# A change to a kernel

A Trainium2 kernel in raw Bass. Each change is traced through the code before it is run; then its result is given, and at the end why.

## The inputs

From the reference program:

~~~python
D_MODEL = 1024
BATCH = 1
SEQ = 256
DEPTH = 1
DEC_BATCH = 8
DEC_SEQ = 1
PAST_LEN = 2048
PAGE_SIZE = 128
GDN_HEADS = 4
GDN_DK = 128
GDN_DV = 128
CONV_WIDTH = 4
GDN_CHUNK = 64
MLA_HEADS = 4
MLA_NOPE = 128
MLA_ROPE = 64
MLA_V = 128
MLA_Q_RANK = 384
MLA_KV_RANK = 256
ROPE_THETA = 10000.0
Q_BLOCK = 128
MLA_SCALE = (MLA_NOPE + MLA_ROPE) ** -0.5
MEM_TOKENS = 256
X_HEADS = 4
X_HEAD_DIM = D_MODEL // X_HEADS
N_EXPERTS = 32
TOP_K = 4
D_FF = D_MODEL
SWIGLU_LIMIT = 7.0
SWIGLU_ALPHA = 1.702
NORM_EPS = 1e-6
GDN_QK_W = GDN_HEADS * GDN_DK
GDN_V_W = GDN_HEADS * GDN_DV
CONV_CH = 2 * GDN_QK_W + GDN_V_W
MLA_OUT_W = MLA_HEADS * MLA_V
MIX_WIDTH = GDN_V_W + MLA_OUT_W
IN_SPLITS = (CONV_CH, GDN_V_W, GDN_HEADS, GDN_HEADS, MLA_Q_RANK, MLA_KV_RANK, MLA_ROPE)
IN_COLS = CONV_CH + GDN_V_W + 2 * GDN_HEADS + MLA_Q_RANK + MLA_KV_RANK + MLA_ROPE
kernel_name = 'hybrid_gdn_mla_xmem_moe_step'
~~~

The reference program's inputs, by name, type and shape:

~~~text
x_prompt: float32 [1, 256, 1024]
x_sample: float32 [8, 1, 1024]
state_gdn: float32 [1, 8, 4, 128, 128]
state_conv: float32 [1, 8, 3, 1536]
cache_latent: float32 [160, 1, 128, 256]
cache_krope: float32 [160, 1, 128, 64]
page_table: int32 [8, 16]
cache_mem_k: float32 [1, 8, 256, 4, 256]
cache_mem_v: float32 [1, 8, 256, 4, 256]
mem_prompt: float32 [1, 256, 1024]
norm_mix: float32 [1, 1024]
w_in: float32 [1, 1024, 2760]
conv_w: float32 [1, 4, 1536]
a_log: float32 [1, 4]
dt_bias: float32 [1, 4]
gdn_norm: float32 [1, 128]
q_norm: float32 [1, 384]
w_uq: float32 [1, 384, 4, 192]
kv_norm: float32 [1, 256]
w_uk: float32 [1, 256, 4, 128]
w_uv: float32 [1, 256, 4, 128]
w_out: float32 [1, 1024, 1024]
norm_x: float32 [1, 1024]
mem_norm: float32 [1, 1024]
w_xq: float32 [1, 1024, 1024]
w_xk: float32 [1, 1024, 1024]
w_xv: float32 [1, 1024, 1024]
w_xo: float32 [1, 1024, 1024]
norm_ffn: float32 [1, 1024]
w_router: float32 [1, 1024, 32]
b_router: float32 [1, 32]
w_e1: float32 [1, 32, 1024, 2048]
b_e1: float32 [1, 32, 2048]
w_e2: float32 [1, 32, 1024, 1024]
b_e2: float32 [1, 32, 1024]
norm_final: float32 [1024]
~~~

## The kernel

This version passes the check below. Parts that the changes do not touch are left out, as marked.

~~~python
import numpy as np
import concourse.bass as bass
from concourse import mybir
F32 = mybir.dt.float32
BF16 = mybir.dt.bfloat16
I32 = mybir.dt.int32
ALU = mybir.AluOpType
ACT = mybir.ActivationFunctionType
AX = mybir.AxisListType.X
P = 128
D = 1024
KD = D // P
SEQ, DEC = 256, 8
TOK = SEQ + DEC
NT = 3
ROWS = (P, P, DEC)
H = 4
CHUNK = 64
CONV = 1536
CB = CONV // P
# ... lines 21 to 30 left out
MEM = 256
# ... lines 32 to 36 left out
C_ID, C_ONE, C_TRI, C_BLK, C_LVL = 0, 128, 256, 384, 512
# ... lines 38 to 51 left out
V_CONV, V_MIX, V_MEM, V_X, V_FFN, V_Q, V_GDN, V_ALL = 0, 48, 56, 64, 72, 80, 83, 84
# ... lines 53 to 83 left out
        self.sem, self.n = sem, 0
    def link(self, eng, ins):
        self.n += 1
        ins.then_inc(self.sem, 1)
        eng.wait_ge(self.sem, self.n)
class Arena:
    def __init__(self, tensor, at):
        self.tensor, self.at = tensor, at
    def take(self, shape, dt=F32):
        n = int(np.prod(shape[1:])) * (2 if dt is BF16 else 4) // 4
        ap = self.tensor[0:shape[0], self.at:self.at + n]
        self.at += n
        assert self.at <= self.tensor.shape[1], self.at
        if dt is not F32:
            ap = ap.bitcast(dt)
        if len(shape) > 2:
            names = "abcd"[:len(shape) - 1]
            ap = ap.rearrange(f"p ({' '.join(names)}) -> p {' '.join(names)}", **{k: n for k, n in zip(names, shape[1:])})
        return ap
def rep(ap, shape):
    return ap.unsqueeze(len(ap.shape)).broadcast_to(shape)
def rep1(ap, shape):
    return ap.unsqueeze(1).broadcast_to(shape)
def cols(t):
    return slice(t * P, t * P + ROWS[t])
def build(nc, x_prompt, x_sample, state_gdn, state_conv, cache_latent, cache_krope, page_table,
# ... lines 110 to 115 left out
    def sem(name, lasting=False):
        s = nc.alloc_semaphore(name)
        if not lasting:
            recent.append(s)
        return s
# ... lines 121 to 127 left out
    vec = keep("vec", [P, V_ALL])
    res = keep("res", [P, NT, D])
    xnT = keep("xnT", [P, KD, TOK])
    arena = keep("arena", [P, ARENA])
    small = keep("small", [P, 64])
    ps = nc.alloc_psum_tensor("ps", [P, 8, 512], F32)
    def c_(at, n=P, rows=P):
        return cst[0:rows, at:at + n]
    ident = c_(C_ID)
    dve_chain, act_chain, pool_chain = (Chain(sem(n, True)) for n in ("dve_steps", "act_steps", "pool_steps"))
    stored = sem("outputs_stored", True)
    n_stored = [0]
    def store(eng, dst, src):
# ... lines 141 to 146 stand in the diff
    x_factors, row_made, row_moved = sem("input_factors"), sem("factor_row_made"), sem("factor_row_moved")
    w_in_loaded = [sem(f"w_in{k}_loaded") for k in range(KD)]
# ... lines 149 to 151 left out
    def norm_steps(tag, src, tiles, gain_at, ready, ready_at, at, dst=None, kept=None, banks=range(8)):
        squared, varied, rooted, scaled = (sem(f"{tag}_{n}") for n in ("squared", "varied", "rooted", "scaled"))
        turned, emptied = sem(f"{tag}_turned"), sem(f"{tag}_emptied")
# ... lines 155 to 159 left out
        def squares(act):
            act.wait_ge(ready, ready_at)
            for t in tiles:
                act_chain.link(act, nc.scalar.activation(junk[0:ROWS[t], :], src[0:ROWS[t], t, :], ACT.Square,
                                                        accum_out=small[0:ROWS[t], t:t + 1]))
            nc.scalar.copy(small[:, 3:4], small[:, 3:4]).then_inc(squared, 1)
            act.wait_ge(varied, 1)
            nc.scalar.activation(small[:, 4:4 + n], small[:, 4:4 + n], ACT.Sqrt).then_inc(rooted, 1)
# ... lines 168 to 172 left out
        def scale(dve, i):
            t, place = tiles[i], i % 2 if kept is None else i
            if i >= 2 and kept is None:
                dve.wait_ge(turned, 2 * (i - 1))
            nc.vector.tensor_scalar(xs[0:ROWS[t], place, :], src[0:ROWS[t], t, :], small[0:ROWS[t], 8 + t:9 + t], None, ALU.mult).then_inc(scaled, 1)
        def turn(pe, i):
            r, place = ROWS[tiles[i]], i % 2 if kept is None else i
            pe.wait_ge(scaled, i + 1)
            for j in range(2):
# ... lines 182 to 186 left out
                last.then_inc(turned, 1)
        def take_out(dve, i):
            r = ROWS[tiles[i]]
            for j in range(2):
                dve.wait_ge(turned, 2 * i + j + 1)
                nc.vector.tensor_tensor(dst[:, 4 * j:4 * j + 4, cols(tiles[i])],
                                        ps[:, banks[(2 * i + j) % nb], :].rearrange("p (k n) -> p k n", k=4)[:, :, 0:r],
                                        rep(vec[:, gain_at + 4 * j:gain_at + 4 * j + 4], [P, 4, r]), ALU.mult).then_inc(emptied, 1)
        return squares, factors, scale, turn, take_out, emptied
    def normed_transposed(tag, src, tiles, *rest_of, **named):
        squares, factors, scale, turn, take_out, _ = norm_steps(tag, src, tiles, *rest_of, **named)
# ... lines 198 to 214 left out
    qkv = heads.take([P, CB, TOK])
# ... lines 216 to 222 left out
    AT_SIG = heads.at
    sig = heads.take([P, CB, TOK])
# ... lines 225 to 230 stand in the diff
    st = keepers.take([P, DEC * H, P])
    otok = keepers.take([P, NT, H, P])
    S = keepers.take([P, H, P])
    gsb = keepers.take([P, 104])
    eg = keepers.take([P, 104])
    gw = keepers.take([P, 8, NT * H])
# ... lines 237 to 275 left out
    rk = keepers.take([P, NT, 2 * H])
# ... lines 277 to 297 left out
    qk_ready, v_ready = sem("conv_qk_ready"), sem("conv_v_ready")
# ... lines 299 to 311 left out
    ap = {n: sem("att_" + n) for n in ("scored", "max", "exp", "probs", "turned", "pt_ready", "out")}
# ... lines 313 to 325 left out
    for _ in range(2):
# ... lines 327 to 334 left out
    def load_sequence(pool, b):
        for slots, rows in ((lat_slots, lat_rows), (kr_slots, kr_rows)):
            pool.indirect_dma_start(slots[b % NSLOT].rearrange("p i n -> p (i n)"), None, rows,
# ... lines 338 to 340 left out
    G_CUM, G_TOT, G_CH, G_SMP, G_BSMP, G_LEFT = 0, 8, 16, 32, 64, 96
    slots = Arena(arena, AT_SLOTS)
# ... lines 343 to 351 stand in the diff
    g1 = {n: sem("gdn_" + n) for n in (
        "squared", "summed", "added", "rooted", "inverted", "neg_abs", "exp", "plus1", "ln", "gates", "sums", "sums_read",
        "exp_sums", "rows_exp", "rows_made", "rows_off", "row_min", "dec_exp", "betas", "betas_read", "turned", "turned_read",
        "products")}
    with nc.Block() as block:
        @block.sync
        def _(sp):
# ... lines 359 to 383 left out
            sp.wait_ge(stored, n_stored[0])
# ... lines 385 to 388 left out
            load_sequence(pool, 0)
# ... lines 390 to 397 stand in the diff
                    for k in range(4):
                        last = pe.transpose(ps[:, 2 * t + j, k * P:(k + 1) * P], res[:, t, (4 * j + k) * P:(4 * j + k + 1) * P], ident)
                    last.then_inc(x_turned, 1)
# ... lines 401 to 403 left out
            last.then_inc(x_turned, 1)
            pe.wait_ge(x_moved, 5)
            for k in range(KD):
                pe.wait_ge(w_in_loaded[k], 16)
                for c in range(FIRST):
                    last = pe.matmul(ps[:, c, 0:TOK], win[:, k, c * P:(c + 1) * P], xnT[:, k, :],
# ... lines 410 to 415 stand in the diff
                    for t in range(NT):
                        r = ROWS[t]
                        last = pe.matmul(ps[:, 7, cols(t)], small[0:r, 8 + t:9 + t].broadcast_to([r, P]), c_(C_ID, r, r), start=True, stop=True)
# ... lines 419 to 541 left out
            for h in range(H):
# ... lines 543 to 549 left out
                last.then_inc(ap["scored"], 1)
# ... lines 551 to 570 left out
            for h in range(H):
                pe.wait_ge(ap["probs"], h + 1)
                if h == 2:
# ... lines 574 to 576 left out
                    pe.matmul(ps[0:DEC, 3, 0:DEC * H], krT[:, SEQ:TOK], qrp[:, 0, :, 0:H], start=False, stop=True).then_inc(ml["snew"], 1)
# ... lines 578 to 581 left out
                last.then_inc(ap["turned"], 1)
            for h in range(H):
                pe.wait_ge(ap["pt_ready"], h + 1)
# ... lines 585 to 587 left out
                pe.matmul(ps[:, bank, P:SEQ], vtok[:, 1, h * P:(h + 1) * P], pT[:, h, SEQ:384], start=False, stop=True).then_inc(ap["out"], 1)
        @block.vector
        def _(dve):
            link = lambda ins: dve_chain.link(dve, ins)
            link(nc.vector.memset(small[:, :], 0.0))
# ... lines 593 to 601 stand in the diff
                    nc.vector.tensor_tensor(xnT[:, 4 * j:4 * j + 4, cols(t)], ps[:, 2 * t + j, :].rearrange("p (k n) -> p k n", k=4),
                                            rep(vec[:, V_MIX + 4 * j:V_MIX + 4 * j + 4], [P, 4, P]), ALU.mult).then_inc(x_moved, 1)
            dve.wait_ge(x_turned, 5)
            nc.vector.tensor_tensor(xnT[:, :, SEQ:TOK], ps[:, 4, 0:KD * DEC].rearrange("p (k n) -> p k n", k=KD),
                                    rep(vec[:, V_MIX:V_MIX + KD], [P, KD, DEC]), ALU.mult).then_inc(x_moved, 1)
            dve.wait_ge(x_rooted, 1)
            nc.vector.reciprocal(small[:, 8:8 + NT], small[:, 4:4 + NT]).then_inc(x_factors, 1)
# ... lines 609 to 614 stand in the diff
            dve.wait_ge(hist_turned, 1)
            nc.vector.tensor_copy(cs[:, :, :, 0:3], ps[:, 7, 0:CB * 24].rearrange("p (c b j) -> p c b j", c=CB, j=3)).then_inc(hist_moved, 1)
            for c in range(CB):
                dve.wait_ge(conv_proj, c + 1)
                nc.vector.tensor_tensor(cs[:, c, :, 3], ps[:, c % FIRST, SEQ:TOK], row[:, SEQ:TOK], ALU.mult)
# ... lines 620 to 641 left out
            nc.vector.tensor_tensor(qkv[:, 0:2 * H, :], qkv[:, 0:2 * H, :], sig[:, 0:2 * H, :], ALU.mult).then_inc(qk_ready, 1)
            nc.vector.tensor_tensor(qkv[:, 2 * H:CB, :], qkv[:, 2 * H:CB, :], sig[:, 2 * H:CB, :], ALU.mult).then_inc(v_ready, 1)
            dve.wait_ge(v_ready, 1)
# ... lines 645 to 740 left out
            for t in range(2):
                dve.wait_ge(g1["betas"], t + 1)
                nc.vector.tensor_tensor(LT[:, t], decT[:, t], ps[:, (6, 3)[t], :].rearrange("p (h n) -> p h n", h=H), ALU.mult).then_inc(g1["betas_read"], 1)
            for t in range(2):
                dve.wait_ge(g1["turned"], t + 1)
# ... lines 746 to 748 left out
                nc.vector.tensor_tensor(vb[:, t], vt, rep(gw[:, 7, 4 * t:4 * t + 4], [P, H, P]), ALU.mult).then_inc(g1["turned_read"], 1)
# ... lines 750 to 752 left out
            def negative_max(h):
                dve.wait_ge(ap["scored"], h + 1)
                for a in (0, SEQ):
                    nc.vector.tensor_tensor(sc[:, h, a:a + P], ps[:, SC_BANKS[h], a:a + P], c_(C_CAUS), ALU.add)
                link(nc.vector.tensor_copy(sc[:, h, P:SEQ], ps[:, SC_BANKS[h], P:SEQ]))
                m = mx[:, 2 * h:2 * h + 2]
                nc.vector.tensor_reduce(m[:, 0:1], sc[:, h, 0:P], AX, ALU.max)
                link(nc.vector.tensor_reduce(m[:, 1:2], sc[:, h, P:384], AX, ALU.max))
                nc.vector.tensor_scalar(m, m, -MLA_SCALE, None, ALU.mult).then_inc(ap["max"], 1)
            def scaled(h):
                dve.wait_ge(ap["exp"], h + 1)
# ... lines 764 to 766 left out
                nc.vector.tensor_scalar(sc[:, h, P:384], sc[:, h, P:384], total[:, 1:2], None, ALU.mult).then_inc(ap["probs"], 1)
# ... lines 768 to 777 left out
            nc.vector.tensor_tensor(snew, ps[0:DEC, 3, 0:DEC * H].rearrange("p (b h) -> p b h", b=DEC), rep(c_(C_ID, DEC, DEC), [DEC, DEC, H]), ALU.mult).then_inc(ml["snew_read"], 1)
# ... lines 779 to 789 stand in the diff
            act.dma_start(vrow[V_CONV:V_MIX, :], conv_w[0].rearrange("j (c p) -> (j c) p", p=P)).then_inc(vec_loaded, 16)
# ... lines 791 to 816 left out
            nc.scalar.activation(sig, qkv[:, :, :], ACT.Sigmoid).then_inc(sig_done, 1)
# ... lines 818 to 820 left out
            nc.scalar.activation(sq[:, :, :], qkv[:, 0:2 * H, :], ACT.Square).then_inc(g1["squared"], 1)
# ... lines 822 to 828 left out
            nc.scalar.activation(rk, rk, ACT.Sqrt).then_inc(g1["rooted"], 1)
# ... lines 830 to 860 left out
            def exps(h):
                act.wait_ge(ap["max"], h + 1)
                for i, (a, b) in enumerate(((0, P), (P, 384))):
                    n = 2 * h + i
                    last = nc.scalar.activation(sc[:, h, a:b], sc[:, h, a:b], ACT.Exp, bias=mx[:, n:n + 1], scale=MLA_SCALE,
                                                accum_out=small[:, 38 + n:39 + n])
                last.then_inc(ap["exp"], 1)
# ... lines 868 to 884 left out
    def sampled_pe(pe, k):
# ... lines 886 to 899 left out
        def score():
            sb, sm_ = (k - 1) // 4, (k - 1) % 4
            pe.wait_ge(sa["even_moved"], 2 * k)
            pe.wait_ge(sa["odd_moved"], 2 * k)
            if sm_ == 0 and sb > 0:
                pe.wait_ge(sa["exp"], sb)
            for j in range(3):
                for i in range(4):
                    keys = KT[:, (k - 1) % 2, i // 2, :]
                    a = (0, P, 2 * P)[j] if i % 2 == 0 else (3 * P, 4 * P, 2 * P)[j]
                    lhs = qlp[:, j, sb, :] if j < 2 else qrp[:, i % 2, sb, :]
                    last = pe.matmul(ps[32 * i:32 * i + 32, 7, sm_ * P:(sm_ + 1) * P], lhs, keys[:, a:a + P],
                                     start=(j == 0), stop=(j == 2), tile_position=(0, 32 * i))
            last.then_inc(sa["scored"], 1)
# ... lines 914 to 951 left out
    def sampled_act(act, k):
        b, m = k // 4, k % 4
        def even(p):
            act.wait_ge(sa["even_turned"], 2 * k + p + 1)
            if k >= 2:
                act.wait_ge(sa["scored"], k - 1)
# ... lines 958 to 960 left out
        if b > 0 and m == 1:
# ... lines 962 to 964 left out
            nc.scalar.activation(Pb[:, :], ps[:, 7, :], ACT.Exp, bias=nmax[:, b - 1:b], scale=MLA_SCALE,
                                 accum_out=lsum[:, b - 1:b]).then_inc(sa["exp"], 1)
# ... lines 967 to 988 left out
        return range(k, k + PER_HEAD)
# ... lines 990 to 1007 stand in the diff
                nc.vector.tensor_copy(X[:, t], ps[:, 2 + t, :].rearrange("p (h n) -> p h n", h=H)).then_inc(x_ready, 1)
            for m in range(1, LEVELS):
                if m + 1 < LEVELS:
                    for t in range(2):
                        dve.wait_ge(y_made, 2 * (m - 1) + t + 1)
                        nc.vector.tensor_tensor(CT[:, t], LT[:, t], level(m + 1), ALU.mult).then_inc(c_ready, 1)
                for k in level_steps(m, False):
                    sampled_dve(dve, k)
                for t in range(2):
                    dve.wait_ge(z_made, 2 * (m - 1) + t + 1)
                    if m + 1 < LEVELS:
                        nc.vector.tensor_tensor(X[:, t], X[:, t], ps[:, t, :].rearrange("p (h n) -> p h n", h=H), ALU.subtract)
# ... lines 1020 to 1025 stand in the diff
                nc.vector.tensor_copy(wT[:, t], ps[:, 2 + t, :].rearrange("p (h n) -> p h n", h=H))
        @block.scalar
# ... lines 1028 to 1044 left out
            for k in range(STEP_SCAN):
                sampled_pool(pool, k)
# ... lines 1047 to 1053 stand in the diff
            for m in range(1, LEVELS):
                for t in range(2):
                    if m > 1:
                        pe.wait_ge(c_ready, 2 * (m - 2) + t + 1)
                    pe.wait_ge(x_ready, 2 * (m - 1) + t + 1)
# ... lines 1059 to 1072 left out
            for t in range(2):
                pe.wait_ge(x_ready, 2 * (LEVELS - 1) + t + 1)
                for h in range(H):
                    pe.matmul(ps[:, t, h * P:(h + 1) * P], XT[:, t, h, :], vb[:, t, h, :], start=True, stop=True)
# ... lines 1077 to 1083 stand in the diff
            for k in range(STEP_SCAN, STEP_HEAD):
                sampled_act(act, k)
# ... lines 1086 to 1090 left out
        def _(dve):
            for i in range(NC):
                t, r = i // 2, CHUNK * (i % 2)
                rows = slice(r, r + CHUNK)
                if i == 0:
                    nc.vector.tensor_copy(vnew[rows, t], u[rows, t]).then_inc(v_ready, 1)
                else:
                    dve.wait_ge(seen, i)
                    nc.vector.tensor_tensor(vnew[rows, t], u[rows, t], ps[rows, 0, :].rearrange("p (h n) -> p h n", h=H), ALU.subtract).then_inc(v_ready, 1)
                for k in chunk_steps(i, 0):
                    sampled_dve(dve, k)
                dve.wait_ge(add_made, i + 1)
                for h in range(H):
                    made = ps[:, 1, h * P:(h + 1) * P]
                    a = G_CH + 2 * (4 * t + h) + i % 2
                    if i == 0:
                        last = nc.vector.tensor_copy(S[:, h, :], made)
                    else:
                        last = nc.vector.scalar_tensor_tensor(S[:, h, :], S[:, h, :], eg[:, a:a + 1], made, ALU.mult, ALU.add)
# ... lines 1110 to 1121 stand in the diff
                t, r = i // 2, CHUNK * (i % 2)
                rows = slice(r, r + CHUNK)
                if i > 0:
                    pe.wait_ge(s_ready, i)
# ... lines 1126 to 1146 stand in the diff
    wk, wv, wout, wxq, wxo = (weight(at) for at in (AT_WK, AT_WV, AT_WOUT, AT_WXQ, AT_WXO))
    memt = Arena(arena, AT_MEMT).take([P, 2, D])
    mem_loaded, wk_loaded, wv_loaded, wout_loaded, wxq_loaded, wxo_loaded = (
        sem(n, True) for n in ("mem_loaded", "wk_loaded", "wv_loaded", "wout_loaded", "wxq_loaded", "wxo_loaded"))
    def load_w_out(sp, half):
        k = slice(4 * half, 4 * half + 4)
        sp.dma_start(wout[:, k], w_out[0, 512 * half:512 * (half + 1)].rearrange("(k p) n -> p k n", p=P)).then_inc(wout_loaded, 16)
    gn = {n: sem("gnorm_" + n) for n in ("sig", "var", "root", "ready", "turned")}
# ... lines 1155 to 1161 stand in the diff
            for half in range(2):
                load_w_out(sp, half)
            store(sp, gdn_prompt[0, 0].rearrange("h k v -> k h v"), S[:, :, :])
# ... lines 1165 to 1167 left out
            sp.wait_ge(sm["updated"], H)
            store(sp, gdn_sample[0].rearrange("b h k v -> k (b h) v"), st[:, :, :])
        @block.scalar
        def _(act):
            sampled_act(act, STEP_HEAD)
            act.wait_ge(sm["seen"], 1)
# ... lines 1174 to 1183 left out
            for k in range(STEP_HEAD, STEPS):
                sampled_pool(pool, k)
# ... lines 1186 to 1196 stand in the diff
            dve.wait_ge(sm["seen"], 1)
            s_k, s_q, k_t, v_t = ps[:, 0, 0:P], ps[:, 0, P:2 * P], ps[:, 1, 0:P], ps[:, 1, P:2 * P]
# ... lines 1199 to 1208 left out
            last.then_inc(sm["read"], 1)
            sampled_dve(dve, STEP_HEAD + 1)
            z = rest[:, :, Z0:Z0 + H * P]
            for h in range(H):
                if h == 1:
                    dve.wait_ge(sm["read"], 1)
# ... lines 1215 to 1221 left out
                dve.wait_ge(sm["outer"], h + 1)
# ... lines 1223 to 1226 left out
                last.then_inc(sm["updated"], 1)
                for k in head_steps(h):
                    sampled_dve(dve, k)
                if h == 2:
                    dve.wait_ge(gn["root"], 1)
                    link(nc.vector.reciprocal(gw[:, 1, :], gw[:, 1, :]))
                    nc.vector.tensor_tensor(o3, o3, rep(gw[:, 1, :], [P, NT * H, P]), ALU.mult).then_inc(gn["ready"], 1)
            for t in range(NT):
                dve.wait_ge(gn["turned"], t + 1)
                nc.vector.tensor_scalar(yT[:, 0:H, cols(t)], ps[:, t, :].rearrange("p (h n) -> p h n", h=H)[:, :, 0:ROWS[t]],
# ... lines 1237 to 1243 stand in the diff
            for h in range(H):
                pe.matmul(ps[32 * h:32 * h + DEC, 0, 2 * P:2 * P + 1], qk[:, h, :], c_(C_ONE, 1), start=True, stop=True, tile_position=(0, 32 * h))
            pe.wait_ge(state_loaded, 16)
            for padded, a in ((kz, 0), (qz, P)):
# ... lines 1248 to 1251 left out
            last.then_inc(sm["seen"], 1)
            sampled_pe(pe, STEP_HEAD)
            sampled_pe(pe, STEP_HEAD + 1)
            pe.wait_ge(sm["read"], 1)
            for h in range(H):
                if h >= 2:
                    pe.wait_ge(sm["updated"], h - 1)
                rows = slice(32 * h, 32 * h + DEC)
                for j in range(2):
                    last = pe.matmul(ps[:, 2 * (h % 2) + j, :], krow[rows, :], delta[rows, 4 * j:4 * j + 4, :], start=True, stop=True, tile_position=(32 * h, 0))
                last.then_inc(sm["outer"], 1)
# ... lines 1263 to 1265 left out
            for t in range(NT):
                pe.wait_ge(sm["updated"], 3 if t < 2 else 4)
# ... lines 1268 to 1270 left out
                last.then_inc(gn["turned"], 1)
    clear_semaphores()
    jn = {n: sem("join_" + n) for n in ("turned", "max", "exp", "coef", "coef_turned", "ready", "summed", "out_ready", "out", "y")}
# ... lines 1274 to 1311 left out
        link = lambda ins: dve_chain.link(dve, ins)
# ... lines 1313 to 1381 left out
    def load_cross_weights(sp):
# ... lines 1383 to 1386 left out
        sp.dma_start(wv, w_xv[0].rearrange("(k p) n -> p k n", p=P)).then_inc(wv_loaded, 16)
        sp.wait_ge(stored, states_stored)
        sp.dma_start(wxq, w_xq[0].rearrange("(k p) n -> p k n", p=P)).then_inc(wxq_loaded, 16)
    memT = Arena(arena, AT_WXO).take([P, KD, MEM])
    squares, factors, scale, turn, take_out, _ = norm_steps("mem", memt, (0, 1), V_MEM, mem_loaded, 16, AT_WXO + KD * MEM, dst=memT, banks=(5, 6))
# ... lines 1392 to 1414 left out
    mk = Arena(arena, AT_QX).take([P, 2, D])
    mkT = Arena(arena, AT_MKT).take([P, KD, MEM])
    mv = Arena(arena, AT_MV).take([P, 2, D])
    qxT = Arena(arena, AT_QX).take([P, KD, TOK])
    oxT = xnT
    G = 4
    Kx = Arena(arena, AT_WK).take([P, G, 2, D])
    Vx = Arena(arena, AT_WV).take([P, G, 2, D])
# ... lines 1423 to 1429 stand in the diff
    full = [sem(f"ring{s}_full", True) for s in range(RING)]
    free = [sem(f"ring{s}_free", True) for s in range(RING)]
    FILLS = 24
    def fill(sp, n, e):
# ... lines 1434 to 1438 left out
        else:
            k = 2 * ((n - 16) // 2)
# ... lines 1441 to 1459 stand in the diff
            store(sp, memv_prompt[0, 0].rearrange("(t p) h n -> p t (h n)", p=P), mv)
# ... lines 1461 to 1463 left out
        def _(pe):
            def memory_part(i):
                t, n = PARTS[i]
                w = wk if i < 4 else wv
# ... lines 1468 to 1473 stand in the diff
                    for s in range(2):
# ... lines 1475 to 1494 stand in the diff
                            for t in range(2):
# ... lines 1496 to 1538 stand in the diff
            def part_out(i):
                t, n = PARTS[i]
                dve.wait_ge(kv_made, i + 1)
                nc.vector.tensor_copy((mk if i < 4 else mv)[:, t, n * 512:(n + 1) * 512], ps[:, i % 4, :]).then_inc(kv_moved, 1)
            def negative_max(h):
                dve.wait_ge(cx["scored"], h + 1)
                m = small[:, 30 + 2 * h:32 + 2 * h]
                link(nc.vector.tensor_reduce(m, ps[:, 4 + h, :].rearrange("p (q n) -> p q n", q=2), AX, ALU.max))
                nc.vector.tensor_scalar(m, m, -X_SCALE, None, ALU.mult).then_inc(cx["max"], 1)
            def probs_out(h):
                dve.wait_ge(cx["turned"], h + 1)
# ... lines 1550 to 1556 stand in the diff
                if i < NT:
                    take_out(dve, i)
# ... lines 1559 to 1583 stand in the diff
                                          "pt_ready", "out", "o_moved_act", "o_moved_dve", "o_turned", "o_done")}
    XPARTS = 3
    MAXR = -(-TOK // SLOTS)
# ... lines 1587 to 1615 left out
    after_wxq = Arena(arena, AT_WXQ)
# ... lines 1617 to 1664 left out
    with nc.Block() as block:
# ... lines 1666 to 1714 left out
        def _(pe):
# ... lines 1716 to 1794 left out
            def score(n):
                pe.wait_ge(sx["moved_act"], 2 * n + 2)
                pe.wait_ge(sx["moved_dve"], 2 * n + 2)
                for j in range(2):
                    for h in range(H):
                        last = pe.matmul(ps[32 * h:32 * h + 32, 4, 0:MEM], qpad[:, 2 * h + j, n, :], KTx[:, n % 2, 2 * h + j, :],
                                         start=(n == 0 and j == 0), stop=(n == DEC - 1 and j == 1), tile_position=(0, 32 * h))
                last.then_inc(sx["scored"], 1)
# ... lines 1803 to 1958 left out
        def _(act):
# ... lines 1960 to 1969 left out
            def squares(t, half=None):
                a, b = (0, D) if half is None else (512 * half, 512 * (half + 1))
                at = 3 if half == 0 else t
                return nc.scalar.activation(junk[t][0:ROWS[t], a:b], res[0:ROWS[t], t, a:b], ACT.Square, accum_out=stat[0:ROWS[t], at:at + 1])
# ... lines 1974 to 2060 left out
            def squares(t, a, b, at):
                act_chain.link(act, nc.scalar.activation(glu[0:ROWS[t], a:b], res[0:ROWS[t], t, a:b], ACT.Square, accum_out=small[0:ROWS[t], at:at + 1]))
# ... lines 2063 to 2169 left out
            nc.vector.tensor_scalar(pS[:, :], pS[:, :], small[:, 48:49], None, ALU.mult).then_inc(sx["probs"], 1)
# ... lines 2171 to 2173 left out
            nc.vector.tensor_copy(pST.rearrange("p s b h -> p s h b"), ps[:, 5, 0:2 * P].rearrange("p (s h b) -> p s h b", s=2, h=H)[:, :, :, 0:16]).then_inc(sx["pt_ready"], 1)
# ... lines 2175 to 2363 left out
~~~

## The check

Each version is built for the chip and then run in the instruction-level simulator with its race detector on. The run must end, and the outputs must be finite and agree with the reference within bounds. A version can fail by a data race, a semaphore race, a deadlock, NaN or inf, wrong values, a read of memory that it has not written, or a refusal by the build. The simulator fills memory that was never written with NaN and refuses most reads of bytes that still belong to an earlier tile.

## Change 1, to the kernel above

~~~diff
--- before.py
+++ after.py
@@ -141,6 +141,7 @@
         n_stored[0] += 16
         eng.dma_start(dst, src).then_inc(stored, 16)
     const_loaded, ident_loaded, x_loaded, vec_loaded = sem("const_loaded"), sem("ident_loaded"), sem("x_loaded", True), sem("vec_loaded")
+    gain_loaded, gain_turned = sem("gain_loaded"), sem("gain_turned")
     vec_turned, vec_moved, small_cleared = sem("vec_turned"), sem("vec_moved"), sem("small_cleared")
     tile_loaded = [sem(f"x_tile{t}_loaded") for t in range(NT)]
     x_turned, x_moved, x_rooted = sem("input_turned"), sem("input_moved"), sem("input_rooted")
@@ -225,6 +226,7 @@
     row = heads.take([P, TOK])
     junk_x = Arena(arena, AT_SIG).take([P, D])
     vrow = Arena(arena, AT_SIG + D).take([V_ALL, P])
+    gain_row = Arena(arena, AT_SIG + D + P).take([KD, P])
     yT = xnT
     AT_SLOTS = 2 * CACHED
     keepers = Arena(arena, AT_STATES)
@@ -343,9 +345,11 @@
     decT, X, CT, qTe, iT, kd, LT, kbe, vb, XT = (slots.take([P, 2, H, P]) for _ in range(10))
     Y, u, vnew, wT = decT, decT, X, CT
     for_sample = Arena(arena, AT_SLOTS)
-    kz, qz = (for_sample.take([P, H, DEC, DEC]) for _ in range(2))
-    qk = for_sample.take([P, H, DEC])
+    kz, qz = (keepers.take([P, H, DEC, DEC]) for _ in range(2))
+    qk = keepers.take([P, H, DEC])
     delta = for_sample.take([P, DEC, P])
+    def level(m):
+        return rep1(c_(C_LVL + m * P), [P, H, P])
     g, beta = gw[:, 6, :].rearrange("p (t h) -> p t h", h=H), gw[:, 7, :].rearrange("p (t h) -> p t h", h=H)
     state_loaded = sem("state_loaded", True)
     decay_loaded = sem("decay_loaded")
@@ -390,8 +394,8 @@
         @block.tensor
         def _(pe):
             pe.wait_ge(ident_loaded, 16)
-            pe.wait_ge(vec_loaded, 7 * 16)
-            pe.transpose(ps[:, 7, 0:V_ALL], vrow[:, :], c_(C_ID, V_ALL, V_ALL)).then_inc(vec_turned, 1)
+            pe.wait_ge(gain_loaded, 16)
+            pe.transpose(ps[:, 5, 0:KD], gain_row[:, :], c_(C_ID, KD, KD)).then_inc(gain_turned, 1)
             for t in range(2):
                 pe.wait_ge(tile_loaded[t], 16)
                 for j in range(2):
@@ -410,6 +414,9 @@
                                      start=(k == 0), stop=(k == KD - 1))
                     if k == KD - 1:
                         last.then_inc(conv_proj, 1)
+                if k == 1:
+                    pe.wait_ge(vec_loaded, 7 * 16)
+                    pe.transpose(ps[:, 7, 0:V_ALL], vrow[:, :], c_(C_ID, V_ALL, V_ALL)).then_inc(vec_turned, 1)
                 if k == 2:
                     pe.wait_ge(vec_moved, 1)
                     pe.wait_ge(x_factors, 1)
@@ -593,9 +600,8 @@
             nc.vector.memset(small[:, 48:49], EPS).then_inc(small_cleared, 1)
             nc.vector.memset(rest[:, 2, :], 0.0).then_inc(rest_cleared, 1)
             nc.vector.memset(cp[:, :, 0:TAPS - 1], 0.0)
-            dve.wait_ge(vec_turned, 1)
-            nc.vector.tensor_copy(vec[:, :], ps[:, 7, 0:V_ALL]).then_inc(vec_moved, 1)
-            dve.wait_ge(vec_moved, 1)
+            dve.wait_ge(gain_turned, 1)
+            link(nc.vector.tensor_copy(vec[:, V_MIX:V_MIX + KD], ps[:, 5, 0:KD]))
             for t in range(2):
                 for j in range(2):
                     dve.wait_ge(x_turned, 2 * t + j + 1)
@@ -609,6 +615,8 @@
             dve.wait_ge(x_factors, 1)
             for j in range(4):
                 nc.vector.tensor_copy(small[32 * j:32 * j + DEC, 11:12], small[0:DEC, 10:11])
+            dve.wait_ge(vec_turned, 1)
+            nc.vector.tensor_copy(vec[:, :], ps[:, 7, 0:V_ALL]).then_inc(vec_moved, 1)
             dve.wait_ge(row_made, 1)
             nc.vector.tensor_copy(row, ps[:, 7, 0:TOK]).then_inc(row_moved, 1)
             dve.wait_ge(row_moved, 1)
@@ -779,11 +787,14 @@
             for t in range(2):
                 dve.wait_ge(g1["products"], t + 1)
                 kk, qk = (ps[:, bank, :].rearrange("p (h n) -> p h n", h=H) for bank in KV_BANKS[t])
-                nc.vector.tensor_tensor(LT[:, t], LT[:, t], kk, ALU.mult)
+                link(nc.vector.tensor_tensor(LT[:, t], LT[:, t], kk, ALU.mult))
                 nc.vector.tensor_tensor(iT[:, t], decT[:, t], qk, ALU.mult)
+                link(nc.vector.tensor_tensor(CT[:, t], LT[:, t], level(0), ALU.mult))
+                nc.vector.tensor_tensor(XT[:, t], rep1(ident, [P, H, P]), CT[:, t], ALU.subtract)
         @block.scalar
         def _(act):
             act.dma_start(cst[:, 0:P], const_f32[:, 0:P]).then_inc(ident_loaded, 16)
+            act.dma_start(gain_row[:, :], norm_mix[0].rearrange("(k p) -> k p", p=P)).then_inc(gain_loaded, 16)
             for at, v, n in ((V_MIX, norm_mix, KD), (V_MEM, mem_norm, KD), (V_X, norm_x, KD),
                              (V_FFN, norm_ffn, KD), (V_Q, q_norm, 3), (V_GDN, gdn_norm, 1)):
                 act.dma_start(vrow[at:at + n, :], v[0].rearrange("(k p) -> k p", p=P)).then_inc(vec_loaded, 16)
@@ -990,18 +1001,12 @@
     def chunk_steps(i, second):
         k = STEP_SCAN + PER_CHUNK * (2 * i + second)
         return range(k, k + PER_CHUNK)
-    x0, x_turned, x_ready = sem("inv_first"), sem("inv_turned"), sem("inv_x_ready")
+    x_turned, x_ready = sem("inv_turned"), sem("inv_x_ready")
     c_ready, y_made, y_moved, z_made = sem("inv_c_ready"), sem("inv_y_made"), sem("inv_y_moved"), sem("inv_z_made")
     uw_made = sem("uw_made")
     with nc.Block() as block:
-        def level(m):
-            return rep1(c_(C_LVL + m * P), [P, H, P])
         @block.vector
         def _(dve):
-            link = lambda ins: dve_chain.link(dve, ins)
-            for t in range(2):
-                link(nc.vector.tensor_tensor(CT[:, t], LT[:, t], level(0), ALU.mult))
-                nc.vector.tensor_tensor(XT[:, t], rep1(ident, [P, H, P]), CT[:, t], ALU.subtract).then_inc(x0, 1)
             for t in range(2):
                 dve_chain.link(dve, nc.vector.tensor_tensor(CT[:, t], LT[:, t], level(1), ALU.mult))
                 dve.wait_ge(x_turned, t + 1)
@@ -1020,6 +1025,11 @@
                     nc.vector.tensor_tensor(XT[:, t], XT[:, t], ps[:, 2 + t, :].rearrange("p (h n) -> p h n", h=H), ALU.subtract).then_inc(x_ready, 1)
                 for k in level_steps(m, True):
                     sampled_dve(dve, k)
+            q_s, k_s = (qkv[:, i * H:(i + 1) * H, SEQ:TOK] for i in range(2))
+            for padded, x in ((kz, k_s), (qz, q_s)):
+                dve_chain.link(dve, nc.vector.memset(padded, 0.0))
+                nc.vector.tensor_copy(padded.rearrange("p h b n -> p h (b n)")[:, :, 0:DEC * DEC:DEC + 1], x)
+            nc.vector.tensor_tensor(qk, q_s, k_s, ALU.mult)
             for t in range(2):
                 dve.wait_ge(uw_made, t + 1)
                 nc.vector.tensor_copy(u[:, t], ps[:, t, :].rearrange("p (h n) -> p h n", h=H))
@@ -1047,7 +1057,6 @@
         @block.tensor
         def _(pe):
             for t in range(2):
-                pe.wait_ge(x0, t + 1)
                 for h in range(H):
                     last = pe.transpose(ps[:, 2 + t, h * P:(h + 1) * P], XT[:, t, h, :], ident)
                 last.then_inc(x_turned, 1)
@@ -1077,7 +1086,7 @@
                     last = pe.matmul(ps[:, 2 + t, h * P:(h + 1) * P], kbe[:, t, h, :], XT[:, t, h, :], start=True, stop=True)
                 last.then_inc(uw_made, 1)
     NC = SEQ // CHUNK
-    seen, v_ready, add_made, s_ready, o_made = (sem(n) for n in ("scan_seen", "scan_v_ready", "scan_add_made", "scan_s_ready", "scan_o_made"))
+    seen, v_ready, add_made, s_ready = (sem(n) for n in ("scan_seen", "scan_v_ready", "scan_add_made", "scan_s_ready"))
     with nc.Block() as block:
         @block.scalar
         def _(act):
@@ -1110,12 +1119,6 @@
                 last.then_inc(s_ready, 1)
                 for k in chunk_steps(i, 1):
                     sampled_dve(dve, k)
-            for t in range(2):
-                dve.wait_ge(o_made, t + 1)
-                dve_chain.link(dve, nc.vector.tensor_copy(otok[:, t], ps[:, t, :].rearrange("p (h n) -> p h n", h=H)))
-                rows = slice(CHUNK if t == 0 else 0, P)
-                dve_chain.link(dve, nc.vector.tensor_tensor(otok[rows, t], otok[rows, t], ps[rows, 2 + t, :].rearrange("p (h n) -> p h n", h=H), ALU.add))
-                nc.vector.tensor_tensor(otok[:, t], otok[:, t], rep(rk[:, t, 0:H], [P, H, P]), ALU.mult)
         @block.tensor
         def _(pe):
             for i in range(NC):
@@ -1126,21 +1129,19 @@
                     for h in range(H):
                         last = pe.matmul(ps[rows, 0, h * P:(h + 1) * P], wT[:, t, h, rows], S[:, h, :], start=True, stop=True)
                     last.then_inc(seen, 1)
-                    for h in range(H):
-                        pe.matmul(ps[rows, 2 + t, h * P:(h + 1) * P], qTe[:, t, h, rows], S[:, h, :], start=True, stop=True)
                 for k in chunk_steps(i, 0):
                     sampled_pe(pe, k)
                 pe.wait_ge(v_ready, i + 1)
+                for h in range(H):
+                    out = ps[rows, 2 + t, h * P:(h + 1) * P]
+                    if i > 0:
+                        pe.matmul(out, qTe[:, t, h, rows], S[:, h, :], start=True, stop=False)
+                    pe.matmul(out, iT[rows, t, h, rows], vnew[rows, t, h, :], start=(i == 0), stop=True)
                 for h in range(H):
                     last = pe.matmul(ps[:, 1, h * P:(h + 1) * P], kd[rows, t, h, :], vnew[rows, t, h, :], start=True, stop=True)
                 last.then_inc(add_made, 1)
                 for k in chunk_steps(i, 1):
                     sampled_pe(pe, k)
-            pe.wait_ge(s_ready, NC)
-            for t in range(2):
-                for h in range(H):
-                    last = pe.matmul(ps[:, t, h * P:(h + 1) * P], iT[:, t, h, :], vnew[:, t, h, :], start=True, stop=True)
-                last.then_inc(o_made, 1)
     AT_WK, AT_MEMT, AT_MV, AT_WOUT, AT_WV, AT_WXQ, AT_WXO = 0, 8192, 10240, 12288, 20480, 28672, 36864
     AT_QX, AT_MKT = AT_WOUT + 3 * D, AT_WOUT + 3 * D + KD * TOK
     weight = lambda at: Arena(arena, at).take([P, KD, D])
@@ -1155,7 +1156,7 @@
     place = Arena(arena, AT_HEADS)
     osq, sig = place.take([P, NT * H, P]), place.take([P, NT, H * P])
     o3 = otok[:, :, :, :].rearrange("p t h n -> p (t h) n")
-    sm = {n: sem("smp_" + n) for n in ("padded", "seen", "read", "outer", "updated")}
+    sm = {n: sem("smp_" + n) for n in ("seen", "read", "outer", "updated")}
     with nc.Block() as block:
         @block.sync
         def _(sp):
@@ -1186,11 +1187,8 @@
         @block.vector
         def _(dve):
             link = lambda ins: dve_chain.link(dve, ins)
-            q_s, k_s = (qkv[:, i * H:(i + 1) * H, SEQ:TOK] for i in range(2))
-            for padded, x in ((kz, k_s), (qz, q_s)):
-                link(nc.vector.memset(padded, 0.0))
-                nc.vector.tensor_copy(padded.rearrange("p h b n -> p h (b n)")[:, :, 0:DEC * DEC:DEC + 1], x)
-            nc.vector.tensor_tensor(qk, q_s, k_s, ALU.mult).then_inc(sm["padded"], 1)
+            for t in range(2):
+                nc.vector.tensor_tensor(otok[:, t], ps[:, 2 + t, :].rearrange("p (h n) -> p h n", h=H), rep(rk[:, t, 0:H], [P, H, P]), ALU.mult)
             nc.vector.memset(otok[:, 2], 0.0)
             link(nc.vector.tensor_scalar(decay_row[:, 1:2], decay_row[:, 0:1], -1.0, None, ALU.mult))
             sampled_dve(dve, STEP_HEAD)
@@ -1237,7 +1235,6 @@
                                         vec[:, V_GDN:V_GDN + 1], None, ALU.mult)
         @block.tensor
         def _(pe):
-            pe.wait_ge(sm["padded"], 1)
             for i, a in ((1, 0), (2, P)):
                 for h in range(H):
                     pe.matmul(ps[32 * h:32 * h + DEC, 1, a:a + P], qkv[:, i * H + h, SEQ:TOK], ident, start=True, stop=True, tile_position=(0, 32 * h))
@@ -1423,7 +1420,6 @@
     kx_loaded = [sem(f"xkey{b}_loaded", True) for b in range(G)]
     vx_loaded = sem("xvalue_loaded", True)
     squares, factors, scale, turn, take_out, x_emptied = norm_steps("x", res, (0, 1, 2), V_X, x_loaded, 32, AT_WOUT, banks=(6, 7))
-    keys_stored = [0]
     RING = 12
     AT_RING = (AT_MEMT, AT_WOUT, AT_MV, AT_MKT, *(AT_WK + 2048 * i for i in range(4)), *(AT_WV + 2048 * i for i in range(4)))
     ring = [arena[:, at:at + 2048] for at in AT_RING]
@@ -1441,19 +1437,18 @@
             src = w_e2[0, bass.ds(e + x, 1), k * P:(k + 2) * P, :].rearrange("a (k p) n -> p (a k) n", p=P)
             sp.dma_start(ring[s].rearrange("p (k n) -> p k n", k=2), src).then_inc(full[s], 16)
     after_wxq = Arena(arena, AT_WXQ)
-    scx = after_wxq.take([P, 8, MEM])
+    scx = Arena(arena, AT_WOUT + D).take([P, 8, MEM])
     pTx = after_wxq.take([P, H, 2, SEQ])
     X_SCALE = XD ** -0.5
     kv_made, kv_moved, mk_turned, mkT_ready = sem("kv_made"), sem("kv_moved"), sem("mk_turned"), sem("mkT_ready")
-    PARTS = ((0, 0), (0, 1), (1, 0), (1, 1), (0, 0), (1, 0), (0, 1), (1, 1))
-    cx = {n: sem("cross_" + n) for n in ("q_made", "q_moved", "scored", "max", "exp", "probs", "turned", "pt_ready", "out", "out_moved")}
+    PARTS = 2 * ((0, 0), (0, 1), (1, 0), (1, 1))
+    cx = {n: sem("cross_" + n) for n in ("keys_stored", "q_made", "q_moved", "scored", "max", "exp", "probs", "turned", "pt_ready", "out", "out_moved")}
     with nc.Block() as block:
         @block.sync
         def _(sp):
             fill(sp, 0, 0)
             sp.wait_ge(kv_moved, 4)
-            store(sp, memk_prompt[0, 0].rearrange("(t p) h n -> p t (h n)", p=P), mk)
-            keys_stored[0] = n_stored[0]
+            sp.dma_start(memk_prompt[0, 0].rearrange("(t p) h n -> p t (h n)", p=P), mk).then_inc(cx["keys_stored"], 16)
             for b in range(G):
                 sp.dma_start(Kx[:, b], cache_mem_k[0, b].rearrange("(s p) h n -> p s (h n)", p=P)).then_inc(kx_loaded[b], 16)
             sp.wait_ge(kv_moved, 8)
@@ -1468,6 +1463,19 @@
                 for k in range(KD):
                     last = pe.matmul(ps[:, i % 4, :], memT[:, k, cols(t)], w[:, k, n * 512:(n + 1) * 512], start=(k == 0), stop=(k == KD - 1))
                 last.then_inc(kv_made, 1)
+            def query(c):
+                if c >= 4:
+                    pe.wait_ge(cx["q_moved"], c - 3)
+                for k in range(KD):
+                    last = pe.matmul(ps[:, c % 4, 0:TOK], wxq[:, k, c * P:(c + 1) * P], xnT[:, k, :], start=(k == 0), stop=(k == KD - 1))
+                last.then_inc(cx["q_made"], 1)
+            def score(h):
+                pe.wait_ge(mkT_ready, h + 1)
+                pe.wait_ge(cx["q_moved"], 2 * h + 2)
+                for q in range(2):
+                    for k in range(2):
+                        last = pe.matmul(ps[:, 4 + h, q * MEM:(q + 1) * MEM], qxT[:, 2 * h + k, q * P:(q + 1) * P], mkT[:, 2 * h + k, :], start=(k == 0), stop=(k == 1))
+                last.then_inc(cx["scored"], 1)
             def probs_turned(h):
                 pe.wait_ge(cx["probs"], h + 1)
                 for q in range(2):
@@ -1475,20 +1483,20 @@
                         last = pe.transpose(ps[:, 4 + h, s * SEQ + q * P:s * SEQ + (q + 1) * P], scx[:, 2 * h + q, s * P:(s + 1) * P], ident)
                 last.then_inc(cx["turned"], 1)
             pe.wait_ge(wk_loaded, 16)
-            for i in range(4):
+            for i in range(8):
+                if i == 4:
+                    pe.wait_ge(wv_loaded, 16)
+                if i >= 4:
+                    pe.wait_ge(kv_moved, i - 3)
                 memory_part(i)
                 if i < NT:
                     turn(pe, i)
             pe.wait_ge(wxq_loaded, 16)
             pe.wait_ge(x_emptied, 2 * NT)
-            for c in range(KD):
+            for c in range(6):
                 if c < 4:
-                    pe.wait_ge(kv_moved, c + 1)
-                else:
-                    pe.wait_ge(cx["q_moved"], c - 3)
-                for k in range(KD):
-                    last = pe.matmul(ps[:, c % 4, 0:TOK], wxq[:, k, c * P:(c + 1) * P], xnT[:, k, :], start=(k == 0), stop=(k == KD - 1))
-                last.then_inc(cx["q_made"], 1)
+                    pe.wait_ge(kv_moved, c + 5)
+                query(c)
                 if c == 3:
                     for j in range(4):
                         for k in range(2):
@@ -1496,43 +1504,43 @@
                                 b = 2 * j + k
                                 last = pe.transpose(ps[:, 4 + j, (2 * k + t) * P:(2 * k + t + 1) * P], mk[:, t, b * P:(b + 1) * P], ident)
                         last.then_inc(mk_turned, 1)
+            for h in range(3):
+                score(h)
+            query(6)
+            query(7)
+            score(3)
+            for h in range(3):
+                probs_turned(h)
             pe.wait_ge(cx["q_moved"], KD)
-            for h in range(H):
-                pe.wait_ge(mkT_ready, h + 1)
-                for q in range(2):
-                    for k in range(2):
-                        last = pe.matmul(ps[:, 4 + h, q * MEM:(q + 1) * MEM], qxT[:, 2 * h + k, q * P:(q + 1) * P], mkT[:, 2 * h + k, :], start=(k == 0), stop=(k == 1))
-                last.then_inc(cx["scored"], 1)
-            pe.wait_ge(wv_loaded, 16)
-            memory_part(4)
-            probs_turned(0)
-            probs_turned(1)
-            memory_part(5)
-            probs_turned(2)
-            probs_turned(3)
-            memory_part(6)
-            memory_part(7)
             for k in range(KD):
-                pe.wait_ge(cx["pt_ready"], H)
-                pe.wait_ge(kv_moved, 6 if k < 4 else 8)
+                if k == 4:
+                    probs_turned(3)
+                pe.wait_ge(cx["pt_ready"], k // 2 + 1)
                 for s in range(2):
-                    last = pe.matmul(ps[:, 4 + k if k < 4 else k - 4, 0:SEQ], mv[:, s, k * P:(k + 1) * P], pTx[:, k // 2, s, :], start=(s == 0), stop=(s == 1))
+                    last = pe.matmul(ps[:, k, 0:SEQ], mv[:, s, k * P:(k + 1) * P], pTx[:, k // 2, s, :], start=(s == 0), stop=(s == 1))
                 last.then_inc(cx["out"], 1)
         @block.scalar
         def _(act):
-            squares(act)
-            act.wait_ge(stored, keys_stored[0])
-            for c in range(KD):
+            def query_out(c):
                 act.wait_ge(cx["q_made"], c + 1)
                 if c == 0:
                     act.wait_ge(mk_turned, 4)
                 nc.scalar.copy(qxT[:, c, :], ps[:, c % 4, 0:TOK]).then_inc(cx["q_moved"], 1)
-            for h in range(H):
+            def exps(h):
                 act.wait_ge(cx["max"], h + 1)
                 for i in (2 * h, 2 * h + 1):
                     last = nc.scalar.activation(scx[:, i, :], ps[:, 4 + h, (i % 2) * MEM:(i % 2 + 1) * MEM], ACT.Exp,
                                                 bias=small[:, 30 + i:31 + i], scale=X_SCALE, accum_out=small[:, 38 + i:39 + i])
                 last.then_inc(cx["exp"], 1)
+            squares(act)
+            act.wait_ge(cx["keys_stored"], 16)
+            for c in range(6):
+                query_out(c)
+            for h in range(3):
+                exps(h)
+            query_out(6)
+            query_out(7)
+            exps(3)
         @block.vector
         def _(dve):
             link = lambda ins: dve_chain.link(dve, ins)
@@ -1550,7 +1558,7 @@
                 nc.vector.tensor_copy(pTx[:, h, :, :].rearrange("p s n -> p (s n)"), ps[:, 4 + h, :]).then_inc(cx["pt_ready"], 1)
             factors(dve)
             scale(dve, 0)
-            for i in range(4):
+            for i in range(8):
                 if i < NT - 1:
                     scale(dve, i + 1)
                 part_out(i)
@@ -1559,25 +1567,30 @@
             for j in range(4):
                 dve.wait_ge(mk_turned, j + 1)
                 nc.vector.tensor_copy(mkT[:, 2 * j:2 * j + 2, :].rearrange("p k n -> p (k n)"), ps[:, 4 + j, :]).then_inc(mkT_ready, 1)
-            negative_max(0)
-            for h in range(H):
-                if h + 1 < H:
-                    negative_max(h + 1)
+            def probs(h):
                 dve.wait_ge(cx["exp"], h + 1)
                 total = small[:, 38 + 2 * h:40 + 2 * h]
                 link(nc.vector.reciprocal(total, total))
                 nc.vector.tensor_tensor(scx[:, 2 * h:2 * h + 2, :], scx[:, 2 * h:2 * h + 2, :], rep(total, [P, 2, MEM]), ALU.mult).then_inc(cx["probs"], 1)
-            part_out(4)
+            def out_moved(k):
+                dve.wait_ge(cx["out"], k + 1)
+                nc.vector.tensor_copy(oxT[:, k, 0:SEQ], ps[:, k, 0:SEQ]).then_inc(cx["out_moved"], 1)
+            negative_max(0)
+            negative_max(1)
+            probs(0)
+            negative_max(2)
+            probs(1)
+            probs(2)
+            negative_max(3)
             probs_out(0)
             probs_out(1)
-            part_out(5)
+            probs(3)
             probs_out(2)
+            for k in range(4):
+                out_moved(k)
             probs_out(3)
-            part_out(6)
-            part_out(7)
-            for k in range(KD):
-                dve.wait_ge(cx["out"], k + 1)
-                nc.vector.tensor_copy(oxT[:, k, 0:SEQ], ps[:, 4 + k if k < 4 else k - 4, 0:SEQ]).then_inc(cx["out_moved"], 1)
+            for k in range(4, KD):
+                out_moved(k)
     clear_semaphores()
     memory_stored = n_stored[0]
     sx = {n: sem("scross_" + n) for n in ("cleared", "q_ready", "turned", "moved_act", "moved_dve", "scored", "max", "exp", "probs", "p_turned",
~~~

### Trace

1. Diff hunks in order.
- New semaphores `gain_loaded`, `gain_turned`; `gain_row` is [8,128] at AT_SIG+D+P.
- `kz`, `qz`, `qk` move to `keepers` (256+256+32 columns); `delta` starts at AT_SLOTS; `level` moves to build scope.
- PE transposes `gain_row` into bank 5; the `vrow` transpose (bank 7) moves to k==1.
- DVE fills V_MIX first and all of `vec` later; ACT issues one extra DMA.
- `CT`, `XT` level 0 moves to the end of the first block; `x0` is removed.
- Padding moves to the inverse block; `padded` is removed.
- Scan: intra-chunk products accumulate in bank 2+t; `o_made` is removed; `otok` is made in the head block.
- Cross block: `scx` at AT_WOUT+D, `pTx` first in `after_wxq`, eight memory parts up front, split queries, scores and outputs, and `cx["keys_stored"]`.

2. Is `gain_row` disjoint? `vrow` takes 128 columns from AT_SIG+D, so `gain_row` starts right behind it. `junk_x` ends at AT_SIG+D. `sig` later covers all three, but the sigmoid follows the end of the projection, which follows both transposes. The DMA is waited for by `pe.wait_ge(gain_loaded, 16)`; the transpose takes 8 partitions with an 8×8 identity.

3. Bank 5: transpose, then DVE `link(...tensor_copy(vec[:, V_MIX:V_MIX + KD], ps[:, 5, 0:KD]))`. The x transposes use banks 0 to 4. Projections overwrite bank 5 only after `pe.wait_ge(x_moved, 5)`, issued on DVE after that copy. `link` also orders the reads of V_MIX behind their write.

4. Can bank 7 collide or deadlock? At k=1 PE waits 7*16 on `vec_loaded`: six vectors plus `conv_w`, so 112 is reached. Its transpose needs nothing from DVE. DVE makes `x_factors`, then waits `vec_turned`, copies and raises `vec_moved`. At k=2 PE waits both before the row matmul into bank 7. No cycle. DVE users of conv taps come behind `row_made`, which depends on `vec_moved`. The V_MIX rewrite follows its readers on the same engine, behind `dve.wait_ge(x_factors, 1)`, whose increment comes on DVE after those readers. Any readers of `vec` on ACT or Pool would be in lines left out.

5. First-block tail. LT is linked before `CT = LT*level(0)`, which is linked before `XT = ident - CT`. The inputs have one PSUM operand at most. `kk, qk =` is local to that function, so it does not disturb the build-level `qk`. PE drops `x0`, but transposes XT in the next block; `iT`, also written without an increment, crosses the same block end. Whether CT or XT columns alias a tensor alive late in the first block lies in lines left out.

6. Inverse block. `link` is gone there; the printed lines use `dve_chain.link`, so no name is missing. `CT` at level 1 overwrites after XT's read, with the first block's end between them. Each `kz` and `qz` memset is linked before the strided copy. Sources are `qkv[:, ..., SEQ:TOK]`, which nothing printed alters before the head block. Readers are PE in the head block, two block ends later. The last keeper column is not printed, so the 544-column growth cannot be totalled.

7. `delta` now covers 1024 columns from AT_SLOTS, exactly `decT`/`u`. `u` was last read by DVE in the scan; `delta` is made in the head block. `vnew`, `iT` and the rest are outside.

8. Scan, i=0: rows 0:64, bank 2, `start=(i == 0)` True, no S term. i=1: rows 64:128, bank 2: the qTe matmul starts, the iT matmul adds. The Trainium skill says a starting matmul clears bits over the bank and written quadrants, not data. Each head's pair closes before the next head starts, so an earlier head's sum stays. i=3 is the same in bank 3. Row 0:64 and 64:128 are different quadrants. Both banks are full on 128 partitions after i=3.

9. Is the restricted iT product equal to the old full one? The old code added qTe·S for the second chunk using S that already held the first, so cross-chunk entries of iT had to be zero. The square block suffices. Operands start at partition 0 or 64 with outputs at 0 or 64; legal. In a 64:128 chunk, a full-row matmul shares row groups with the 64-row one, so these are not two disjoint row tiles running at once.

10. S race? PE waits `s_ready, i`; qTe reads S; then kd matmuls raise `add_made`. DVE changes S only after `add_made, i + 1`, and matmuls complete in order. `vnew` is covered by `v_ready, i + 1`.

11. Head: DVE reads banks 2 and 3 for `otok`. PE's first printed writes are banks 1 and 0. Banks 2,3 are written by `outer` at h=1, after `pe.wait_ge(sm["read"], 1)`, which DVE raises later in its FIFO. ACT waits only `seen` in the printed part; its later reads are left out, while DVE waits `read` at h==1 before work fitting the norm.

12. Cross addresses: `scx` is 13312..15360; AT_QX is 15360, `mkT` 17472..19520, `mv` 10240..12288. The x norm starts at 12288 and AT_QX leaves it 3072 columns. Is its scratch live when ACT writes scx? `exps` waits `max`, hence `scored`, hence every `turn`; ACT's own squares precede. Ring slot 1 overlaps scx, but only `fill(sp, 0, 0)` is printed in this block.

13. `pTx` is 28672..30720, inside `wxq`, k=0 and 1. `probs_out(0)` waits `turned`, produced after `query(7)` and `score(3)` on PE, so no query still reads it.

14. Memory loop: part 4 waits `kv_moved` 1, part 7 waits 4. DVE interleaves scale, part_out, take_out for 0..2, then part_out to 7. scale(2) waits `turned` 2, from turn(0). Queries 0..3 wait 5..8, matching banks. Query 4 waits `q_moved` 1; ACT's first copy needs `mk_turned` 4, issued in c==3, before that wait. `keys_stored` protects `mk` under `qxT`. The key store no longer counts in `stored`, but its own wait at 16 is exact.

15. Scores: score(2) needs `q_moved` 6, given by ACT's first six copies. exps 0..2 need max 1..3; DVE gives them as max0, max1, probs0, max2. ACT then copies 6,7; score(3) needs 8; max3 and exps(3) follow. probs_turned 0..2 then satisfy probs_out.

16. Outputs: k=0,1 need pt_ready 1; k=2,3 need 2. At k=4 PE waits `probs` 4, raised before DVE's out_moved loop; then pt_ready 3. k=6 needs pt_ready 4, after DVE's out_moved 0..3, which need only out 1..4. Bank 4 was emptied by probs_out(0), bank 7 by probs_out(3). Banks 0..3 are free at `q_moved` 8. `oxT` writes over `xnT` follow the last query.

17. No fault is met in the printed lines. The riskiest new access is the pTx write over wxq, closed by `dve.wait_ge(cx["turned"], h + 1)` with PE's order. What remains is hidden aliasing of CT/XT and keeper space. The forecast is a pass.

Verdict before the run: it passes the check (chance of passing: 83 in 100).

### Result

The version passed the check. It also gave the right result on a Trainium2 chip.

## Why change 1 passed

A near version failed with a semaphore race:

~~~text
SemaphoreRace: Activation (I-4010) waits for semaphore $103 outputs_stored >= 160, which can be met by SP (I-3725) (incremented it to 160) and also by SP (I-3731) (incremented it to 176): on hardware the wait may pass after either.
~~~

From that version to this one:

~~~diff
--- before.py
+++ after.py
@@ -1421,5 +1421,4 @@
     vx_loaded = sem("xvalue_loaded", True)
     squares, factors, scale, turn, take_out, x_emptied = norm_steps("x", res, (0, 1, 2), V_X, x_loaded, 32, AT_WOUT, banks=(6, 7))
-    keys_stored = [0]
     RING = 12
     AT_RING = (AT_MEMT, AT_WOUT, AT_MV, AT_MKT, *(AT_WK + 2048 * i for i in range(4)), *(AT_WV + 2048 * i for i in range(4)))
@@ -1439,10 +1438,10 @@
             sp.dma_start(ring[s].rearrange("p (k n) -> p k n", k=2), src).then_inc(full[s], 16)
     after_wxq = Arena(arena, AT_WXQ)
-    scx = after_wxq.take([P, 8, MEM])
+    scx = Arena(arena, AT_WOUT + D).take([P, 8, MEM])
     pTx = after_wxq.take([P, H, 2, SEQ])
     X_SCALE = XD ** -0.5
     kv_made, kv_moved, mk_turned, mkT_ready = sem("kv_made"), sem("kv_moved"), sem("mk_turned"), sem("mkT_ready")
     PARTS = 2 * ((0, 0), (0, 1), (1, 0), (1, 1))
-    cx = {n: sem("cross_" + n) for n in ("q_made", "q_moved", "scored", "max", "exp", "probs", "turned", "pt_ready", "out", "out_moved")}
+    cx = {n: sem("cross_" + n) for n in ("keys_stored", "q_made", "q_moved", "scored", "max", "exp", "probs", "turned", "pt_ready", "out", "out_moved")}
     with nc.Block() as block:
         @block.sync
@@ -1450,6 +1449,5 @@
             fill(sp, 0, 0)
             sp.wait_ge(kv_moved, 4)
-            store(sp, memk_prompt[0, 0].rearrange("(t p) h n -> p t (h n)", p=P), mk)
-            keys_stored[0] = n_stored[0]
+            sp.dma_start(memk_prompt[0, 0].rearrange("(t p) h n -> p t (h n)", p=P), mk).then_inc(cx["keys_stored"], 16)
             for b in range(G):
                 sp.dma_start(Kx[:, b], cache_mem_k[0, b].rearrange("(s p) h n -> p s (h n)", p=P)).then_inc(kx_loaded[b], 16)
@@ -1536,5 +1534,5 @@
                 last.then_inc(cx["exp"], 1)
             squares(act)
-            act.wait_ge(stored, keys_stored[0])
+            act.wait_ge(cx["keys_stored"], 16)
             for c in range(6):
                 query_out(c)
~~~

The easiest place to break was the wait before ACT overwrites `mk`. `qxT` starts at AT_QX, where `mk` lies, so `query_out(0)` may write only after the key store has read `mk`.

In the earlier passing kernel ACT waited on the shared `stored`. There `kv_moved` could reach 8 only through `part_out(4)` to `part_out(7)`, behind `dve.wait_ge(cx["exp"], h + 1)`. ACT had therefore passed its wait before SP could issue the value store. This change moves all eight parts to the front, and that order is gone.

The near version kept `act.wait_ge(stored, keys_stored[0])`. Its message says `outputs_stored >= 160` can be met by the increment to 160 and by the one to 176. These are likely the key store and the value store.

Here `.then_inc(cx["keys_stored"], 16)` and `act.wait_ge(cx["keys_stored"], 16)` leave one producer. The race rule comes from the message. The Trainium skill's page on DMA adds that two DMAs in flight on one semaphore can fill the count before the first has landed.

The same diff moves `scx` off `wxq`. With the old address, `exps(1)` would write columns that `query(6)` still reads at k=0 (768 to 895), with nothing ordering them. The near version had that address too, but its message reports only the semaphore race, so no run shown here tests this second hazard.

The trace in hindsight. The forecast was right. Step 14 decided it: it saw that `keys_stored` protects `mk` under `qxT` and that the wait at 16 is exact. It did not say why the shared `stored` would now fail, and step 17 named the `pTx` write as the riskiest access instead. Steps 4, 5, 6 and 11 left doubts on unprinted lines: readers of `vec`, aliasing of CT and XT, keeper space, and ACT's later reads. The pass shows that the build had the space and that the simulator met no fault there; the chip run gave the right result.

To carry over. When work is moved earlier so that a second DMA store can be issued before another engine passes its wait on the first, check whether both stores increment the semaphore of that wait. A count that was exact under the old order can then be met by either store, unless the second is issued only after the first has completed.
